# A change to a kernel

A Trainium2 kernel in Tile. Each change is traced through the code before it is run; then its result is given, and at the end why.

## The inputs

From the reference program:

~~~python
D_MODEL = 1024
BATCH = 1
SEQ = 256
DEPTH = 2
HEAD_DIM = 64
N_HEADS = D_MODEL // HEAD_DIM
MIX_WIDTH = N_HEADS * HEAD_DIM
N_MIXERS = 3
Q_BLOCK = 128
ROPE_THETA = 10000.0
EPS = 1e-6
NEG_INF = -1e30
BIG = 1e30
SCALE = HEAD_DIM ** -0.5
NSA_KV_HEADS = 4
NSA_CMP_LEN = 32
NSA_CMP_STRIDE = 16
NSA_SLC_LEN = 64
NSA_TOPK = 16
NSA_WINDOW = 512
NSA_Q_BLOCK = 64
A_IN = MIX_WIDTH + 6 * NSA_KV_HEADS * HEAD_DIM + 3 * N_HEADS + MIX_WIDTH
SWA_KV_HEADS = 2
SWA_WINDOW = 128
B_IN = MIX_WIDTH + 2 * SWA_KV_HEADS * HEAD_DIM + MIX_WIDTH
C_IN = 3 * MIX_WIDTH + N_HEADS + MIX_WIDTH
DEPTH_2 = 1
CHUNK = 64
N_META = 16
QBLK = 128
SB_HEADS = 8
SB_HEAD_DIM = D_MODEL // SB_HEADS
DF_HEADS = 8
DF_HEAD_DIM = D_MODEL // (2 * DF_HEADS)
SB_W = SB_HEADS * SB_HEAD_DIM
DF_QK_W = DF_HEADS * 2 * DF_HEAD_DIM
DF_V_W = DF_HEADS * 2 * DF_HEAD_DIM
IN_W = 3 * SB_W + 2 * DF_QK_W + DF_V_W
D_FF = -(-(8 * D_MODEL) // (3 * 256)) * 256
_drawn_inputs = setup_inputs
def setup_inputs(seed=0):
    out = dict(first_inputs(seed))
    for name, value in second_inputs(seed + 1).items():
        if name != "x":
            out[name + "_2"] = value
    return out
def setup_inputs(seed=0):
    import zlib
    import numpy as np
    out = dict(_drawn_inputs(seed))
    spreads = {}
    factors = {'norm_gains': 6.056,
     'a_q_gain': 8.0,
     'a_k_gain': 8.0,
     'a_cmp_pos': 3.177,
     'b_q_gain': 8.0,
     'b_k_gain': 8.0,
     'b_sinks': 64.0,
     'b_gate_2': 22.488,
     'lam_q1_2': 24.248,
     'subln_g_2': 71.064,
     'meta_2': 8.0,
     'norm_mix_g_2': 8.0,
     'w_gate_2': 4.451,
     'lam_k1_2': 7.657,
     'lam_q2_2': 8.0,
     'lam_k2_2': 8.0,
     'w_br_sb_2': 5.866,
     'norm_ffn_g_2': 8.0,
     'w_ffn_gate_2': 3.647,
     'w_ffn_up_2': 3.422,
     'w_ffn_down_2': 3.42}
    for name, (base, spread) in spreads.items():
        noise = np.random.default_rng([zlib.crc32(name.encode()), seed]).standard_normal(out[name].shape)
        drawn = base * np.exp(spread * noise) if base else spread * noise
        out[name] = jnp.asarray(drawn.astype(out[name].dtype))
    for name, factor in factors.items():
        out[name] = (out[name] * factor).astype(out[name].dtype)
    return out
~~~

## The kernel

This version passes the check below. Parts that the changes do not touch are left out, as marked.

~~~python
import math
from contextlib import ExitStack
import ml_dtypes
import numpy as np
import concourse.bass as bass
import concourse.tile as tile
from concourse import mybir
from concourse._compat import with_exitstack
F32 = mybir.dt.float32
F32R = mybir.dt.float32r
BF = mybir.dt.bfloat16
I32 = mybir.dt.int32
AF = mybir.ActivationFunctionType
OP = mybir.AluOpType
AX = mybir.AxisListType
PSUM = bass.MemoryType.PSUM
P = 128
D = 1024
T = 256
NM = 16
L = T + NM
KT = D // P
EPS = 1e-6
NEG = -1e30
FF = 2816
NF = FF // P
CH = 1024
RSQ = float(0x5F3759DF)
GI = {"q": 0, "kc": 1, "ks": 2, "kw": 3, "bq": 4, "bk": 5}
@with_exitstack
def tile_kernel(ctx: ExitStack, tc: tile.TileContext, A, out, stop=None):
    nc = tc.nc
    V, S, G, TE = nc.vector, nc.scalar, nc.gpsimd, nc.tensor
    cst = ctx.enter_context(tc.tile_pool(name="cst", bufs=1))
    wp = ctx.enter_context(tc.tile_pool(name="wp", bufs=4))
    ap_ = ctx.enter_context(tc.tile_pool(name="act", bufs=3))
    sm = ctx.enter_context(tc.tile_pool(name="small", bufs=2))
    pp = ctx.enter_context(tc.tile_pool(name="pp", bufs=1, space=PSUM))
    ctx.enter_context(tc.manual_schedule())
    def bank(shape=(P, 512)):
        return pp.tile(list(shape), F32, name="a", bufs=7)
    wst = A["wst"]
    NCHUNK = wst.shape[0]
    RAW, AHEAD = 4, 2
    raws, parts_ = [], []
    def load_w():
        i = len(raws)
        if i < NCHUNK:
            raws.append(wp.tile([P, CH], F32, name="wraw", bufs=RAW))
            nc.sync.dma_start(raws[i], wst[i])
    def split_w():
        i = len(parts_)
        if i < NCHUNK:
            hi = wp.tile([P, CH], F32R, name="whi", bufs=3)
            S.activation(hi, raws[i], AF.Copy)
            lo = wp.tile([P, CH], F32R, name="wlo", bufs=3)
            V.tensor_sub(lo, raws[i], hi.bitcast(F32))
            parts_.append((hi, lo))
            raws[i] = None
            load_w()
    wpos = [0]
    def next_w():
        i = wpos[0]
        wpos[0] += 1
        r = parts_[i]
        parts_[i] = None
        return r
    flight = []
    flags = set()
    def spawn(g, prio=5):
        flight.append([prio, g, 9])
    def sweep(lo, hi):
        for it in sorted([f for f in flight if lo <= f[2] < hi], key=lambda f: f[2]):
            try:
                p = next(it[1])
                it[0] = 5 if p is None else p
            except StopIteration:
                flight.remove(it)
    def step(mm=None, *then, split=True):
        for g in then:
            g()
        if mm is not None:
            mm()
        for f in flight:
            f[2] = f[0]
        sweep(0, 1)
        if mm is not None and split:
            split_w()
        sweep(1, 9)
    def drain(n=64):
        while flight and n:
            step()
            n -= 1
    def of(set_):
        return lambda kt: (set_[0][:, kt, :], set_[1][:, kt, :])
    def new_act(n=T):
        return (ap_.tile([P, KT, n], F32R, name="ah"), ap_.tile([P, KT, n], F32R, name="al"))
    def b_chunk(act, ps, k, nk, ncols=512, c0=0):
        def run():
            kts = CH // ncols
            hi, lo = next_w()
            for j in range(kts):
                kt = k * kts + j
                aH, aL = act(kt)
                wh = hi[:, j * ncols:(j + 1) * ncols]
                wl = lo[:, j * ncols:(j + 1) * ncols]
                for t in range(2):
                    o = ps[t][:, :ncols]
                    sl = slice(c0 + t * P, c0 + t * P + P)
                    TE.matmul(o, aH[:, sl], wh, start=kt == 0, stop=False)
                    TE.matmul(o, aH[:, sl], wl, start=False, stop=False)
                    TE.matmul(o, aL[:, sl], wh, start=False, stop=kt == nk - 1)
        return run
    def g_banks():
        return [bank() for _ in range(2)]
    def group_b(act, then=None, nk=KT, ncols=512, c0=0):
        ps = g_banks()
        n = nk // (CH // ncols)
        for k in range(n):
            if k == n - 1 and then is not None:
                step(b_chunk(act, ps, k, nk, ncols, c0))
                then(ps)
            else:
                step(b_chunk(act, ps, k, nk, ncols, c0))
    def a_half(act, o, cols, w, half):
        hi, lo = w
        for kt in range(4 * half, 4 * half + 4):
            aH, aL = act(kt)
            wh = hi[:, kt * P:(kt + 1) * P]
            wl = lo[:, kt * P:(kt + 1) * P]
            TE.matmul(o, wh, aH[:, cols], start=kt == 0, stop=False)
            TE.matmul(o, wh, aL[:, cols], start=False, stop=False)
            TE.matmul(o, wl, aH[:, cols], start=False, stop=kt == KT - 1)
    def a_chunk(act, o, cols):
        def run():
            w = next_w()
            a_half(act, o, cols, w, 0)
            a_half(act, o, cols, w, 1)
        return run
    gT = cst.tile([P, 4, KT], F32, name="gT")
    nc.scalar.dma_start(gT, A["gT"])
    xT = ap_.tile([P, KT, T], F32, name="ah")
# ... lines 143 to 149 left out
    x = cst.tile([P, 2, D], F32, name="x")
# ... lines 151 to 153 left out
    wk_cm = tc.tile_pool(name="wk1", bufs=2)
    wk = wk_cm.__enter__()
    ident = cst.tile([P, P], F32, name="ident")
    nc.gpsimd.dma_start(ident, A["ident"])
    pos_i = cst.tile([P, 2], I32, name="pos_i")
    nc.gpsimd.dma_start(pos_i, A["pos"])
    invf = cst.tile([P, 32], F32, name="invf")
    nc.gpsimd.dma_start(invf, A["invf"].to_broadcast([P, 32]))
    qkg = cst.tile([P, 6, 64], F32, name="qkg")
    nc.gpsimd.dma_start(qkg, A["qkg"][None, :, :].to_broadcast([P, 6, 64]))
    mask = wk.tile([P, 256], F32, name="mask", bufs=1)
    nc.gpsimd.dma_start(mask, A["mask"])
    cpos = cst.tile([P, 2, 16], F32, name="cpos")
    nc.gpsimd.dma_start(cpos, A["cpos"])
    cw1 = ap_.tile([P, 2, 16, 64], F32, name="al")
    cw2 = cst.tile([P, P], F32, name="cw2")
# ... lines 170 to 172 left out
    perm = cst.tile([P, P], F32, name="perm")
    nc.gpsimd.dma_start(perm, A["perm"])
    cm = cst.tile([P, 2, 2, 16], F32, name="cm")
    nc.gpsimd.dma_start(cm, A["cm"])
    gmask = cst.tile([64, 4], F32, name="gmask")
    nc.gpsimd.dma_start(gmask, A["gmask"])
    nc.gpsimd.dma_start(cw1, A["cw1"])
    def rsqrt_into(y, v, t, eng=G):
        eng.tensor_scalar(y.bitcast(I32), v.bitcast(I32), -0.5, RSQ, op0=OP.mult, op1=OP.add)
        for _ in range(3):
            eng.tensor_mul(t, y, y)
            eng.tensor_mul(t, t, v)
            eng.tensor_scalar(t, t, -0.5, 1.5, op0=OP.mult, op1=OP.add)
            eng.tensor_mul(y, y, t)
    def rms(ssq, n, width, keep=None, eng=G):
        v = sm.tile([P, 32], F32, name="rms_v")[:ssq.shape[0], :n]
        t = sm.tile([P, 32], F32, name="rsq_t")[:ssq.shape[0], :n]
        y = keep if keep is not None else sm.tile([P, 32], F32, name="rsq_y")[:ssq.shape[0], :n]
        eng.tensor_scalar(v, ssq, 1.0 / width, EPS, op0=OP.mult, op1=OP.add)
        rsqrt_into(y, v, t, eng)
        return y
    def bcast_row(rstd, dst, n):
        ps = bank()
        TE.matmul(ps[:, :n], rstd.to_broadcast([n, P]), ident[:n, :n], start=True, stop=True)
        V.tensor_copy(dst, ps[:, :n])
    junk = cst.tile([P, 512], BF, name="junk")
    def row_stats(piece, acc):
        S.activation(junk[:, :piece.shape[-1]], piece, AF.Square, accum_out=acc)
# ... lines 201 to 214 left out
    def q_stack(qn, p0, d):
        ps = bank((P, 2, T))
        for j in range(2):
            for t in range(2):
                TE.transpose(ps[:, j, t * P:(t + 1) * P],
                             qn[t][:, (p0 + j) * P:(p0 + j + 1) * P], ident)
        S.activation(d[0:64, :, 0, :], ps[0:64], AF.Copy)
        S.activation(d[64:128, :, 1, :], ps[64:128], AF.Copy)
        V.tensor_sub(d[64:128, :, 0, :], ps[0:64], d[0:64, :, 0, :].bitcast(F32))
        V.tensor_sub(d[0:64, :, 1, :], ps[64:128], d[64:128, :, 1, :].bitcast(F32))
    def k_stack(kn, h, kH, kL):
        ps = bank((P, 2, T))
        for j in range(2):
            for t in range(2):
                TE.transpose(ps[:, j, t * P:(t + 1) * P], kn[t][:, h + j, :], ident)
        S.activation(kH[:, h:h + 2, :], ps, AF.Copy)
        V.tensor_sub(kL[:, h:h + 2, :], ps, kH[:, h:h + 2, :].bitcast(F32))
    def tb(tab, t, a, b):
        return (tab[0][:, t, 0:a, None, :].to_broadcast([P, a, b, 64]),
                tab[1][:, t, 0:a, None, :].to_broadcast([P, a, b, 64]))
    def rope_mul(src, a, b, tab, t, t2):
        cb, sb = tb(tab, t, a, b)
        s4, t4 = (z.rearrange("p (a b d) -> p a b d", a=a, b=b) for z in (src, t2))
        V.tensor_mul(t4[:, :, :, 0:32], s4[:, :, :, 32:64], sb[:, :, :, 0:32])
        V.tensor_mul(t4[:, :, :, 32:64], s4[:, :, :, 0:32], sb[:, :, :, 32:64])
        G.tensor_mul(s4, s4, cb)
    def norm_group(ps, nh, a, b, tab, rs_row, kdst=None, qdst=None):
        n = nh * 64
        ssq = sm.tile([P, 2, 8], F32, name="ssqh")[:, :, :nh]
        ro = []
        for t in range(2):
            ro.append(wk.tile([P, 512], F32, name="qsrc", bufs=5)[:, :n])
            S.activation(ro[t], ps[t], AF.Copy, scale=rs_row[:, t:t + 1])
            sq = wk.tile([P, 512], F32, name="tmp", bufs=2)[:, :n]
            G.tensor_mul(sq, ro[t], ro[t])
            t2 = wk.tile([P, 512], F32, name="tmp", bufs=2)[:, :n]
            rope_mul(ro[t], a, b, tab, t, t2)
            V.tensor_reduce(ssq[:, t, :], sq.rearrange("p (h d) -> p h d", d=64), axis=AX.X, op=OP.add)
            V.tensor_add(ro[t], ro[t], t2)
            yield
        v = sm.tile([P, 2, 8], F32, name="vh")[:, :, :nh]
        y = sm.tile([P, 2, 8], F32, name="yh")[:, :, :nh]
        z = sm.tile([P, 2, 8], F32, name="zh")[:, :, :nh]
        G.tensor_scalar(v, ssq, 1.0 / 64, EPS, op0=OP.mult, op1=OP.add)
        rsqrt_into(y, v, z)
        yield
        res = []
        for t in range(2):
            o3 = ro[t].rearrange("p (h d) -> p h d", d=64)
            if kdst is not None:
                r = wk.tile([P, 8, 2, 64], F32, name="t4k", bufs=2)[:, :nh]
                V.tensor_mul(r, o3[:, :, None, :].to_broadcast([P, nh, 2, 64]),
                             y[:, t, :, None, None].to_broadcast([P, nh, 2, 64]))
                res.append(r.rearrange("p h e d -> p h (e d)"))
            else:
                V.tensor_mul(o3, o3, y[:, t, :, None].to_broadcast([P, nh, 64]))
                res.append(ro[t])
        yield
        if kdst is not None:
            for h in range(0, nh, 2):
                k_stack(res, h, *kdst)
                if h % 4 == 2:
                    yield
        else:
            qst, pair0 = qdst
            for p0 in range(0, nh // 2, 2):
                d = wk.tile([P, 2, 2, T], F32R, name="qst", bufs=4)
                qst[pair0 + p0] = d[:, 0]
                qst[pair0 + p0 + 1] = d[:, 1]
                q_stack(res, p0, d)
                yield
    ssq0 = sm.tile([P, 2, 2], F32, name="ssq0", bufs=1)
    a1 = new_act()
    for kt in range(KT):
# ... lines 289 to 291 left out
        if kt in (1, 3):
            split_w()
    act1 = of(a1)
    rstd = cst.tile([P, 2], F32, name="rstd0")
    hr = cst.tile([P, 2], F32, name="hr0")
    trig = cst.tile([P, 3, 2, 32], F32, name="trig")
    def rope_table(names):
        n = len(names)
        ct = wk.tile([P, 2, n, 64], F32, name="ct%d" % n, bufs=3 - n)
        st = wk.tile([P, 2, n, 64], F32, name="st%d" % n, bufs=3 - n)
# ... lines 302 to 309 left out
        return ct, st
    tabs = {}
    lam = cst.tile([P, 1], F32, name="lam")
    lam_init = 0.8 - 0.6 * math.exp(-0.3 * 0)
    def prepare():
        posf = sm.tile([P, 2], F32, name="rssq")
        G.tensor_copy(posf, pos_i)
        ang = wk.tile([P, 512], F32, name="tmp", bufs=2)[:, 0:128].rearrange("p (a t d) -> p a t d", a=2, t=2)
        rn = wk.tile([P, 512], F32, name="tmp", bufs=2)[:, 0:64].rearrange("p (t d) -> p t d", t=2)
        a0 = ang[:, 0]
        for t in range(2):
            G.tensor_scalar(a0[:, t, :], invf, posf[:, t:t + 1], None, op0=OP.mult)
        MAGIC = 1.5 * 2 ** 23
        c1 = 6.28125
        c2 = float((np.array([2 * math.pi - c1], np.float32).view(np.uint32)
                    & np.uint32(0xFFFFF000)).view(np.float32)[0])
        c3 = float(np.float32(2 * math.pi - c1 - c2))
        G.tensor_scalar(rn, a0, 1.0 / (2 * math.pi), MAGIC, op0=OP.mult, op1=OP.add)
        G.tensor_scalar(rn, rn, -MAGIC, None, op0=OP.add)
        yield
        for c in (c1, c2, c3):
            V.scalar_tensor_tensor(a0, rn, -c, a0, op0=OP.mult, op1=OP.add)
        V.tensor_scalar(ang[:, 1], a0, math.pi / 2, None, op0=OP.add)
        V.tensor_scalar(rn, ang[:, 1], math.pi, -2 * math.pi, op0=OP.is_gt, op1=OP.mult)
        V.tensor_add(ang[:, 1], ang[:, 1], rn)
        pi_lo = float(np.nextafter(np.float32(math.pi), np.float32(0)))
        V.tensor_scalar(ang, ang, pi_lo, -pi_lo, op0=OP.min, op1=OP.max)
        S.activation(trig[:, 0:2], ang, AF.Sin)
        V.tensor_scalar(trig[:, 2], trig[:, 0], -1.0, None, op0=OP.mult)
        tabs["c"] = rope_table([None])
        for t in range(2):
            for cg in range(2):
                row_stats(x[:, t, cg * 512:(cg + 1) * 512], ssq0[:, cg, t:t + 1])
        yield
        r = sm.tile([P, 2], F32, name="rssq")
        G.tensor_add(r, ssq0[:, 0, :], ssq0[:, 1, :])
        rms(r, 2, D, keep=rstd)
        G.tensor_scalar(hr, rstd, 0.5, None, op0=OP.mult)
        yield
        tabs["k"] = rope_table(["ks", "kw"])
        tabs["q"] = rope_table(["q"])
        lamv = wk.tile([P, 4, 64], F32, name="sm_f", bufs=1)
        nc.sync.dma_start(lamv, A["lamv"][None, :, :].to_broadcast([P, 4, 64]))
        for _ in range(4):
            yield
        lv = lamv.rearrange("p (a b) d -> p a b d", b=2)
        lp = lv[:, :, 0, :]
        G.tensor_mul(lp, lp, lv[:, :, 1, :])
        ls = sm.tile([P, 2], F32, name="rssq")
        V.tensor_reduce(ls, lp, axis=AX.X, op=OP.add)
        S.activation(ls, ls, AF.Exp)
        G.tensor_sub(lam, ls[:, 0:1], ls[:, 1:2])
        G.tensor_scalar(lam, lam, lam_init, None, op0=OP.add)
    kH = wk.tile([P, 8, T], F32R, name="kH", bufs=1)
    kL = wk.tile([P, 8, T], F32R, name="kL", bufs=1)
    VS = wk.tile([P, 2, 512], F32, name="VS", bufs=1)
    kcH = wk.tile([P, 64], F32R, name="kcH", bufs=1)
    kcL = wk.tile([P, 64], F32R, name="kcL", bufs=1)
    vbd = wk.tile([64, 4, 64], F32, name="vbd", bufs=1)
    gate = cst.tile([P, 2, 3, 16], F32, name="gate")
    def compress(ps):
        kv = []
        for t in range(2):
            o = wk.tile([P, 512], F32, name="qsrc", bufs=5)
            S.activation(o, ps[t], AF.Copy, scale=rstd[:, t:t + 1])
            t2 = wk.tile([P, 512], F32, name="tmp", bufs=2)[:, :256]
            rope_mul(o[:, :256], 1, 4, tabs["c"], t, t2)
            V.tensor_add(o[:, :256], o[:, :256], t2)
            kv.append(o)
        yield
        blks = []
        for kind in range(2):
# ... lines 382 to 386 left out
            kt2 = wk.tile([P, 4, P], F32, name="tmp", bufs=2)
# ... lines 388 to 396 left out
            blk = wk.tile([P, 16, 64], F32, name="t4k", bufs=2)
            G.memset(blk, 0.0)
            b4 = blk.rearrange("p j (g c) -> p g c j", g=4)
            for g in range(4):
                for h in range(2):
                    src = kt2[:, g, 8 * h:8 * h + 120].rearrange("p (c j) -> p c j", j=8)
                    G.tensor_add(b4[:, g, 0:15, 8 * h:8 * h + 8], src,
                                 cpos[:, kind, None, 8 * h:8 * h + 8].to_broadcast([P, 15, 8]))
            blks.append(blk)
            yield
        yield
        hid = bank()
        for kind in range(2):
            for j in range(16):
                TE.matmul(hid[0:64, kind * 64:kind * 64 + 64], blks[kind][:, j, :], cw1[:, kind, j, :],
                          start=j == 0, stop=j == 15)
        h0 = wk.tile([64, P], F32, name="h0", bufs=1)
        h1 = wk.tile([64, P], F32, name="h1", bufs=1)
        V.tensor_copy(h0, hid[0:64, 0:P])
        V.tensor_mul(h1, h0, h0)
        V.tensor_scalar(h1, h1, 0.044715, 1.0, op0=OP.mult, op1=OP.add)
        V.tensor_mul(h1, h1, h0)
        yield
        S.activation(h1, h1, AF.Tanh, scale=math.sqrt(2.0 / math.pi))
        V.tensor_scalar(h1, h1, 0.5, 0.5, op0=OP.mult, op1=OP.add)
        V.tensor_mul(h1, h1, h0)
        yield
        pt = bank()
        TE.transpose(pt[:, 0:64], h1, ident[0:64, 0:64])
        hT = wk.tile([P, 64], F32, name="sm_f", bufs=1)
        V.tensor_copy(hT, pt[:, 0:64])
        yield
        pt = bank()
        TE.matmul(pt[0:64, 0:P], hT, cw2, start=True, stop=True)
        V.tensor_copy(h1, pt[0:64, 0:P])
        cssq = sm.tile([64, 2], F32, name="oss")[:, 0:1]
        S.activation(h0[:, 0:64], h1[:, 0:64], AF.Square, accum_out=cssq)
        crs = rms(cssq, 1, 64)
        for g in range(4):
            V.tensor_scalar(vbd[:, g, :], h1[:, 64:128], gmask[:, g:g + 1], None, op0=OP.mult)
        yield
        yield
        kcd = wk.tile([64, 2, 64], F32, name="sm_f", bufs=1)
        for e in range(2):
            V.scalar_tensor_tensor(kcd[:, e, :], h1[:, 0:64], crs, qkg[0:64, GI["kc"], :],
                                   op0=OP.mult, op1=OP.mult)
        yield
        pt = bank()
        TE.transpose(pt[:, 0:64], kcd.rearrange("p e d -> p (e d)"), ident[0:64, 0:64])
        V.tensor_copy(kcH, pt[:, 0:64])
        V.tensor_sub(kcL, pt[:, 0:64], kcH.bitcast(F32))
        flags.add("compress")
    def values(ps):
        for t in range(2):
            S.activation(VS[:, t, :], ps[t], AF.Copy, scale=rstd[:, t:t + 1])
        flags.add("values")
        yield
    def branch_gates(pz):
        gl = wk.tile([48, T], F32, name="sm_f", bufs=1)
        S.activation(gl, pz[0:48, 0:T], AF.Copy)
        yield
        pt = bank()
        for t in range(2):
            TE.transpose(pt[:, 48 * t:48 * t + 48], gl[:, t * P:(t + 1) * P], ident[0:48, 0:48])
            S.activation(gate[:, t].rearrange("p b h -> p (b h)"), pt[:, 48 * t:48 * t + 48], AF.Tanh,
                         scale=hr[:, t:t + 1])
        G.tensor_scalar(gate, gate, 0.5, 0.5, op0=OP.mult, op1=OP.add)
        flags.add("gates")
        yield
    PcT = {}
    def cmp_attend(half):
        while not {"compress", "gates"} <= flags or not all(4 * half + j in qst for j in range(4)):
            yield
        pc = bank((P, 2, 4, 2, 16))
        for h in range(8 * half, 8 * half + 8):
            g, r = divmod(h, 4)
            q = qst[h // 2][:, h % 2, :]
            for t in range(2):
                o = pc[:, t, r, g - 2 * half, :]
                TE.matmul(o, q[:, t * P:(t + 1) * P], kcH[:, g * 16:g * 16 + 16],
                          start=h == 8 * half and t == 0, stop=False, skip_group_check=True)
                TE.matmul(o, q[:, t * P:(t + 1) * P], kcL[:, g * 16:g * 16 + 16], start=False,
                          stop=h == 8 * half + 7 and t == 1, skip_group_check=True)
        s = wk.tile([P, 2, 8, 16], F32, name="cs", bufs=1)
        pc4 = pc.rearrange("p t r g c -> p t (r g) c")
        cmb = [cm[:, i, :, None, :].to_broadcast([P, 2, 8, 16]) for i in range(2)]
        V.tensor_add(s, pc4, cmb[0])
        mx = sm.tile([P, 2, 8], F32, name="cmx", bufs=1)
        V.tensor_reduce(mx, s, axis=AX.X, op=OP.max)
        G.tensor_sub(s, s, mx[:, :, :, None].to_broadcast([P, 2, 8, 16]))
        yield
        S.activation(s, s, AF.Exp, scale=0.125)
        ss = sm.tile([P, 2, 8], F32, name="css", bufs=1)
        V.tensor_reduce(ss, s, axis=AX.X, op=OP.add)
        V.reciprocal(ss, ss)
        gv = gate[:, :, 0, 8 * half:8 * half + 8].rearrange("p t (g r) -> p t r g", g=2)
        ssv = ss.rearrange("p t (r g) -> p t r g", g=2)
        V.tensor_mul(ssv, ssv, gv)
        G.tensor_mul(s, s, cmb[1])
        pz_ = wk.tile([P, 2, 4, 64], F32, name="pcz", bufs=1)
        G.memset(pz_, 0.0)
        for t in range(2):
            G.tensor_mul(pz_[:, t, :, 32 * half:32 * half + 32].rearrange("p r (g c) -> p r g c", g=2),
                         s[:, t].rearrange("p (r g) c -> p r g c", g=2),
                         ssv[:, t, :, :, None].to_broadcast([P, 4, 2, 16]))
        yield
        while half and unit["pv"] < 8:
            yield
        d = wk.tile([64, 4, T], F32, name="pcT", bufs=1)
        for r0 in range(0, 4, 2):
            pt = bank((P, 2, T))
            for j in range(2):
                for t in range(2):
                    TE.transpose(pt[0:64, j, t * P:(t + 1) * P], pz_[:, t, r0 + j, :], ident)
            S.activation(d[:, r0:r0 + 2, :], pt[0:64], AF.Copy)
        PcT[half] = d
        yield
    pos, unit = {}, {"sc": 0, "tr": 0, "pv": 0, "n": 0}
    def attend(u, lanes, score, m2, dst, cmp_h=None, sink=None):
        mx = sm.tile([P, 2, 2], F32, name="mx", bufs=3)
        nm = sm.tile([P, 2, 2], F32, name="nm", bufs=3)
        su = sm.tile([P, 2, 2], F32, name="su", bufs=3)
        pr = {}
        for t in range(2):
# ... lines 521 to 523 left out
            pr[t] = wk.tile([P, 2, nk], F32, name="pr_%d" % t, bufs=3)
# ... lines 525 to 528 left out
        if sink is not None:
            sk = sm.tile([P, 2, 2], F32, name="sk", bufs=3)
# ... lines 531 to 557 left out
        for b in range(2):
# ... lines 559 to 562 left out
            pT.append(wk.tile([P, 384], F32, name="pT", bufs=3))
            S.activation(pT[b], tp[:, 0:384], AF.Copy)
        yield 2
        while unit["pv"] != u or (cmp_h is not None and ("values" not in flags or cmp_h // 8 not in PcT)):
            yield 2
        unit["pv"] += 1
        for b, (vals, half, pair, first, last) in enumerate(lanes):
            if pair not in pos:
                pos[pair] = pp.tile([P, T], F32, name="pv", bufs=1)
# ... lines 572 to 577 left out
        if half == 1:
            ob = wk.tile([P, T], F32, name="ob", bufs=3)
# ... lines 580 to 583 left out
            f = wk.tile([P, T], F32, name="sm_f", bufs=1)
# ... lines 585 to 589 left out
    def starter(make, ready, total):
        def go():
            u = unit["n"]
            if u < total and ready(u) and unit["tr"] >= u - 2:
                spawn(make(u), 4)
                unit["n"] += 1
        return go
    def z_row(rstd):
        row = wk.tile([P, T], F32, name="rowb", bufs=1)
        for t in range(2):
            bcast_row(rstd[:, t:t + 1], row[:, t * P:(t + 1) * P], P)
        return row
    def silu_z(pz, row, f):
        zt = wk.tile([P, 2, T], F32, name="qsrc", bufs=5)
        V.tensor_mul(zt, pz, row[:, None, :].to_broadcast([P, 2, T]))
        sz = wk.tile([P, 2, T], F32, name="sz", bufs=3)
        S.activation(sz, zt, AF.Tanh, scale=0.5)
        G.tensor_scalar(zt, zt, 0.5, None, op0=OP.mult)
        V.scalar_tensor_tensor(sz, sz, 1.0, zt, op0=OP.add, op1=OP.mult)
        yield
        szs[f] = sz[:, 0, :]
        szs[f + 1] = sz[:, 1, :]
    def z_pair(act, row, f):
        pz = bank((P, 2, T))
        for j in range(2):
            step(a_chunk(act, pz[:, j, :], slice(0, T)))
        spawn(silu_z(pz, row, f))
    def residual(ps, cg, ssq):
        for t in range(2):
            xs = x[:, t, cg * 512:(cg + 1) * 512]
            V.tensor_add(xs, ps[t], xs)
            row_stats(xs, ssq[:, cg, t:t + 1])
    def finish_rows(ssq, keep, tiles=(0, 1)):
        v = sm.tile([P, 2], F32, name="fr_v")
        w = sm.tile([P, 2], F32, name="fr_w")
        c = slice(tiles[0], tiles[-1] + 1)
        V.tensor_add(v[:, c], ssq[:, 0, c], ssq[:, 1, c])
        V.tensor_scalar(v[:, c], v[:, c], 1.0 / D, EPS, op0=OP.mult, op1=OP.add)
        V.tensor_scalar(keep[:, c].bitcast(I32), v[:, c].bitcast(I32), -0.5, RSQ, op0=OP.mult, op1=OP.add)
        V.tensor_scalar(v[:, c], v[:, c], -0.5, None, op0=OP.mult)
        for _ in range(3):
            for t in tiles:
                k = keep[:, t:t + 1]
                V.scalar_tensor_tensor(w[:, t:t + 1], k, k, v[:, t:t + 1], op0=OP.mult, op1=OP.mult)
            for t in tiles:
                k = keep[:, t:t + 1]
                V.scalar_tensor_tensor(k, w[:, t:t + 1], 1.5, k, op0=OP.add, op1=OP.mult)
    def after_proj(ps, cg, ssq, nxt, gidx, c0, keep):
        residual(ps, cg, ssq)
        if cg == 1:
            finish_rows(ssq, keep)
        yield
        to_feat(x, cg, nxt, lambda kt: gT[:, gidx, kt:kt + 1], c0)
        yield
    OUT_ORDER = ((0, 0), (0, 1), (1, 0), (1, 1), (0, 2), (1, 2), (0, 3), (1, 3))
    def out_proj(act, nxt, gidx, c0=0, before=None):
        ssq = sm.tile([P, 2, 2], F32, name="ssq")
        keep = sm.tile([P, 2], F32, name="rstd", bufs=3)
        ps = [g_banks(), g_banks()]
        for cg, k in OUT_ORDER:
            if before is not None:
                before(cg, k)
            if k == 3:
                step(b_chunk(act, ps[cg], k, KT),
                     lambda: spawn(after_proj(ps[cg], cg, ssq, nxt, gidx, c0, keep)))
            else:
                step(b_chunk(act, ps[cg], k, KT))
        return keep
    qst, szs, pairs_done = {}, {}, set()
    spawn(prepare())
    group_b(act1, lambda ps: spawn(compress(ps)))
    group_b(act1, lambda ps: spawn(norm_group(ps, 8, 2, 4, tabs["k"], rstd, kdst=(kH, kL))))
    group_b(act1, lambda ps: spawn(norm_group(ps, 8, 1, 8, tabs["q"], rstd, qdst=(qst, 0))))
    group_b(act1, lambda ps: spawn(norm_group(ps, 8, 1, 8, tabs["q"], rstd, qdst=(qst, 4))))
    pz = bank()
    step(a_chunk(act1, pz[:, 0:T], slice(0, T)))
    spawn(branch_gates(pz))
    og = new_act()
    kHv = kH.rearrange("p (b g) t -> p b g t", b=2)
    kLv = kL.rearrange("p (b g) t -> p b g t", b=2)
    def head1(h):
        g, q = h // 4, qst[h // 2][:, h % 2, :]
        def score(t, nk, pv):
            TE.matmul(pv, q[:, t * P:(t + 1) * P], kHv[:, :, g, 0:nk], start=True, stop=False)
            TE.matmul(pv, q[:, t * P:(t + 1) * P], kLv[:, :, g, 0:nk], start=False, stop=True)
        lanes = [(lambda t, b=b: VS[:, t, b * 256 + g * 64:b * 256 + g * 64 + 64], h % 2, h // 2, b == 0, False)
                 for b in range(2)]
        return attend(h, lanes, score, mask, og, cmp_h=h)
    start1 = starter(head1, lambda u: u // 2 in qst, 16)
    rowb = z_row(rstd)
    spawn(cmp_attend(0))
    ps = g_banks()
    for k in range(4):
        step(b_chunk(act1, ps, k, KT), start1)
    spawn(values(ps))
    def z1(f):
        pz = bank((P, 2, T))
        for j in range(2):
            step(a_chunk(act1, pz[:, j, :], slice(0, T)), start1)
        spawn(silu_z(pz, rowb, f))
    z1(0)
    z1(2)
    spawn(cmp_attend(1))
    z1(4)
    z1(6)
    a2 = new_act()
    def before(start):
        def go(cg, k):
            start()
            while not {2 * k, 2 * k + 1} <= pairs_done:
                step(None, start)
        return go
    rstd1 = out_proj(of(og), a2, 1, before=before(start1))
    if stop == "nsa":
        drain()
        nc.sync.dma_start(out.rearrange("o (t p) d -> p (o t) d", p=P), x)
        wk_cm.__exit__(None, None, None)
        return
    tabs["bk"] = rope_table(["bk"])
    tabs["bq"] = rope_table(["bq"])
    sinkb = cst.tile([P, 16], F32, name="sinkb")
    nc.gpsimd.dma_start(sinkb, A["sinks"].to_broadcast([P, 16]))
    maskw = wk.tile([P, 256], F32, name="mask", bufs=1)
    nc.gpsimd.dma_start(maskw, A["maskw"])
    mT = wk.tile([P, KT, NM], F32, name="mT", bufs=1)
    nc.gpsimd.dma_start(mT, A["metaT"])
    bH = wk.tile([P, 2, T], F32R, name="kH", bufs=1)
    bL = wk.tile([P, 2, T], F32R, name="kL", bufs=1)
    VB = wk.tile([P, 2, P], F32, name="VS", bufs=1)
    act2 = of(a2)
    qst.clear()
    szs.clear()
    pairs_done.clear()
    unit.update(sc=0, tr=0, pv=0, n=0)
    row = cst.tile([P, L], F32, name="row")
    xn = new_act(L)
    def first2(ps):
        spawn(norm_group([p[:, 0:P] for p in ps], 2, 1, 2, tabs["bk"], rstd1, kdst=(bH, bL)))
        for t in range(2):
            S.activation(VB[:, t, :], ps[t][:, P:2 * P], AF.Copy, scale=rstd1[:, t:t + 1])
        spawn(norm_group([p[:, 2 * P:4 * P] for p in ps], 4, 1, 4, tabs["bq"], rstd1, qdst=(qst, 0)))
    def meta_part():
        mf = wk.tile([P, KT, NM], F32, name="mf", bufs=1)
        G.tensor_mul(mf, mT, gT[:, 2, :, None].to_broadcast([P, KT, NM]))
        G.tensor_copy(xn[0][:, :, 0:NM], mf)
        G.tensor_sub(xn[1][:, :, 0:NM], mf, xn[0][:, :, 0:NM].bitcast(F32))
        sq = wk.tile([P, KT, NM], F32, name="mf", bufs=1)
        G.tensor_mul(sq, mT, mT)
        one = wk.tile([P, P], F32, name="sm_f", bufs=1)
        G.memset(one, 1.0)
        yield
        yield
# ... lines 742 to 744 left out
        mssq = sm.tile([P, NM], F32, name="mssq", bufs=1)
        V.tensor_copy(mssq, pt[:, 0:NM])
        rms(mssq, NM, D, keep=row[:, 0:NM])
        yield
    og2 = new_act()
    def pair2(i):
        g = i // 4
        def score(t, nk, pv):
            for e in range(2):
                q = qst[i][:, e, t * P:(t + 1) * P]
                TE.matmul(pv[:, e, :], q, bH[:, g, 0:nk], start=e == 0, stop=False, skip_group_check=True)
                TE.matmul(pv[:, e, :], q, bL[:, g, 0:nk], start=False, stop=e == 1, skip_group_check=True)
        lanes = [(lambda t: VB[:, t, g * 64:g * 64 + 64], e, i, True, True) for e in range(2)]
        return attend(i, lanes, score, maskw, og2, sink=sinkb[:, 2 * i:2 * i + 2])
    start2 = starter(pair2, lambda u: u in qst, 8)
    group_b(act2, first2)
    rowb = z_row(rstd1)
    spawn(meta_part())
    group_b(act2, lambda ps: spawn(norm_group(ps, 8, 1, 8, tabs["bq"], rstd1, qdst=(qst, 2))))
    ps = g_banks()
    for k in range(2):
        step(b_chunk(act2, ps, k, KT, 256), start2)
    spawn(norm_group([p[:, 0:256] for p in ps], 4, 1, 4, tabs["bq"], rstd1, qdst=(qst, 6)))
    def z2(f):
        pz = bank((P, 2, T))
        for j in range(2):
            step(a_chunk(act2, pz[:, j, :], slice(0, T)), start2)
        spawn(silu_z(pz, rowb, f))
    for f in range(0, 8, 2):
# ... lines 774 to 781 left out
    wk_cm = tc.tile_pool(name="wk2", bufs=2, reuse_waits="tile")
    wk = wk_cm.__enter__()
    ntri = wk.tile([P, P], F32, name="ntri", bufs=1)
    nc.sync.dma_start(ntri, A["ntri"])
    none_ = wk.tile([P, P], F32, name="none", bufs=1)
    G.memset(none_, -1.0)
    cb = wk.tile([P, 368], BF, name="cb", bufs=1)
    nc.sync.dma_start(cb, A["cb"])
    sbmb, identb = cb[:, 0:240], cb[:, 240:368]
    distm = wk.tile([P, 416], F32, name="distm", bufs=1)
    nc.sync.dma_start(distm, A["distm"])
    subg = wk.tile([P, 1], F32, name="subg", bufs=1)
    nc.sync.dma_start(subg, A["subg"])
    rowq = wk.tile([P, T], F32, name="rowq", bufs=1)
    def rows_part():
        for t in range(2):
            bcast_row(rstd2[:, t:t + 1], row[:, NM + t * P:NM + (t + 1) * P], P)
        G.tensor_scalar(rowq, row[:, NM:L], P ** -0.5, None, op0=OP.mult)
        yield
    feats, tails = {}, {}
    def scaled(pz, rowb, n):
        f = wk.tile([P, L], F32, name="feat", bufs=3)[:, :n]
        V.tensor_mul(f, pz[:, :n], rowb)
        return f
    def key_part(key, pz, rowb, n, tag, ends):
        f = scaled(pz, rowb, n)
        if ends:
            e = wk.tile([P, NM], F32, name=tag + "e", bufs=4)
            G.tensor_copy(e, f[:, n - NM:n])
            tails[key] = e
        h = wk.tile([P, L], F32R, name=tag + "h", bufs=4)[:, :n]
        l = wk.tile([P, L], F32R, name=tag + "l", bufs=4)[:, :n]
        S.activation(h, f, AF.Copy)
        G.tensor_sub(l, f, h.bitcast(F32))
        feats[key] = (h, l)
        yield
    def value_part(key, pz):
# ... lines 819 to 824 left out
        v = wk.tile([P, 2, P], F32, name="fv", bufs=4)
        v2 = wk.tile([NM, P], F32, name="fv2", bufs=4)
# ... lines 827 to 833 left out
    def sb_ends(p):
        keys = [(n, 2 * p + j) for j in range(2) for n in ("sk", "sq")]
        while not all(k in tails for k in keys):
# ... lines 837 to 844 left out
        t2 = wk.tile([NM, 2, NM], F32, name="t2", bufs=2)
# ... lines 846 to 849 left out
        sp2 = wk.tile([NM, 2, NM], F32, name="sp2", bufs=2)
        V.scalar_tensor_tensor(sp2, z2, 0.0, t2, op0=OP.max, op1=OP.add)
        TE.matmul(z2, ntri[0:NM, 0:NM], sp2, start=False, stop=True, skip_group_check=True)
        ae = wk.tile([NM, 2, NM], F32, name="ae", bufs=2)
# ... lines 854 to 857 left out
    def sb_head(h):
        kh, kl = feats.pop(("sk", h))
        qh, ql = feats.pop(("sq", h))
        z = bank()[:, 0:400]
        for i, (o, kc, qc) in enumerate(((z[:, 0:T], slice(0, P), slice(0, T)),
                                         (z[:, T:400], slice(P, 2 * P), slice(112, T)))):
            TE.matmul(o, kh[:, kc], qh[:, qc], start=i == 0, stop=False, skip_group_check=True)
            TE.matmul(o, kh[:, kc], ql[:, qc], start=False, stop=False, skip_group_check=True)
# ... lines 866 to 868 left out
        a = wk.tile([P, 416], F32, name="a416", bufs=4)[:, :400]
# ... lines 870 to 873 left out
        sp = wk.tile([P, 416], F32, name="a416", bufs=4)[:, :400]
# ... lines 875 to 889 left out
        po = pp.tile([P, T], F32, name="pv", bufs=1)
# ... lines 891 to 897 left out
    def zero_part():
        for i in range(2):
            hz = wk.tile([P, 2, T], F32R, name="qzh%d" % i, bufs=1)
            lz = wk.tile([P, 2, T], F32R, name="qzl%d" % i, bufs=1)
            if i == 0:
                zero = wk.tile([P, T], F32, name="zero", bufs=1)
# ... lines 904 to 910 left out
    def df_query(h, pz):
        f = scaled(pz, row[:, NM:L], T)
        hz, lz = qz[h % 2]
        for e in range(2):
            sl = slice(64 * e, 64 * e + 64)
            S.activation(hz[sl, e, :], f[sl], AF.Copy)
            G.tensor_sub(lz[sl, e, :], f[sl], hz[sl, e, :].bitcast(F32))
        feats["dq", h] = (hz, lz)
        yield
    def df_head(h):
        kh, kl = feats.pop(("dk", h))
        hz, lz = feats.pop(("dq", h))
        bias = wk.tile([P, 416], F32, name="a416", bufs=4)
        G.tensor_scalar(bias, distm, 8.0 * 2.0 ** -(h + 1), None, op0=OP.mult)
        yield 4
        mx = sm.tile([P, 2, 2], F32, name="mx", bufs=3)
        nm = sm.tile([P, 2, 2], F32, name="nm", bufs=3)
        su = sm.tile([P, 2, 2], F32, name="su", bufs=3)
        ex = {}
        for t in range(2):
            nk, b0 = (144, 0) if t == 0 else (L, 144)
            for e in range(2):
                o = bank()[:, :nk]
                c = slice(t * P, (t + 1) * P)
                TE.matmul(o, hz[:, e, c], kh[:, :nk], start=True, stop=False)
                TE.matmul(o, hz[:, e, c], kl[:, :nk], start=False, stop=False)
                TE.matmul(o, lz[:, e, c], kh[:, :nk], start=False, stop=True)
                ex[t, e] = wk.tile([P, nk], F32, name="ex%d%d" % (t, e), bufs=2)
# ... lines 939 to 959 left out
        wT = wk.tile([P, 384], F32, name="wT", bufs=2)
# ... lines 961 to 964 left out
        wT2 = wk.tile([NM, 2 * P], F32, name="wT2", bufs=2)
# ... lines 966 to 970 left out
        od = pp.tile([P, 2, P], F32, name="pv", bufs=1)
# ... lines 972 to 976 left out
        on = wk.tile([P, 2, P], F32, name="on", bufs=2)
        S.activation(on, od, AF.Copy)
        yield
        oss = sm.tile([P, 2], F32, name="oss")
# ... lines 981 to 999 left out
    def pump():
        wait_[0] -= 1
        if jobs and wait_[0] <= 0 and jobs[0][0] in feats and jobs[0][1] in feats:
            a_, b_, f, h = jobs.pop(0)
            if f is sb_head and h % 2 == 0:
                spawn(sb_ends(h // 2), 4)
            spawn(f(h), 4)
            wait_[0] = 3
    held = []
    def a_block(cols, n, part, lead=None):
        if lead is None:
            pz = bank()
            step(a_chunk(actn, pz[:, :n], cols), pump)
        else:
            pz, w, hold = lead
            step(lambda: a_half(actn, pz[:, :n], cols, w, 1), pump)
            if hold:
                held.append(part(pz))
# ... lines 1018 to 1022 left out
    actn = of(xn)
    full, own = slice(0, L), slice(NM, L)
    lead = [(bank(), next_w()) for _ in range(2)]
    for pz, w in lead:
        def mm(pz=pz, w=w):
            a_half(actn, pz[:, :L], full, w, 0)
        step(mm, split=False)
    G.tensor_scalar(subg, subg, 1.0 - lam_init, None, op0=OP.mult)
    lead = [(pz, w, i == 0) for i, (pz, w) in enumerate(lead)]
    nc.scalar.preload_act_table_set("natural_log_exp_and_others")
    for p in range(4):
        for h in (2 * p, 2 * p + 1):
            a_block(full, L, lambda pz: key_part(("sk", h), pz, row, L, "k", True), lead.pop(0) if lead else None)
        for h in (2 * p, 2 * p + 1):
            a_block(own, T, lambda pz: key_part(("sq", h), pz, rowq, T, "q", True))
        for h in (2 * p, 2 * p + 1):
            a_block(full, L, lambda pz: value_part(("sv", h), pz))
        if p == 0:
            spawn(zero_part())
    for h in range(8):
        a_block(full, L, lambda pz: key_part(("dk", h), pz, row, L, "k", False))
        a_block(own, T, lambda pz: df_query(h, pz))
        a_block(full, L, lambda pz: value_part(("dv", h), pz))
    gt = wk.tile([P, 2, 2 * D], F32, name="gt", bufs=1)
    def gate_part(ps, cg, bg):
        for t in range(2):
            V.scalar_tensor_tensor(gt[:, t, cg * 512:(cg + 1) * 512], ps[t], rstd2[:, t:t + 1], bg,
                                   op0=OP.mult, op1=OP.add)
        yield
    for cg in range(4):
        bg = wk.tile([P, 512], F32, name="bg", bufs=2)
        nc.gpsimd.dma_start(bg, A["bgate"][:, cg * 512:(cg + 1) * 512].to_broadcast([P, 512]))
        ps = g_banks()
        for k in range(4):
            step(b_chunk(actn, ps, k, KT, c0=NM), pump)
        spawn(gate_part(ps, cg, bg))
    def tanh_part():
        while len(df_done) < 8:
            yield
        for cg in range(4):
            for t in range(2):
                sl = gt[:, t, cg * 512:(cg + 1) * 512]
                S.activation(sl, sl, AF.Tanh, scale=0.5)
            if cg % 2 == 1:
                yield
        flags.add("tanh")
    spawn(tanh_part())
    def ysb_part(ps, cg):
        while "tanh" not in flags:
            yield
        for t in range(2):
            g = gt[:, t, cg * 512:(cg + 1) * 512]
            V.scalar_tensor_tensor(g, g, 1.0, ps[t], op0=OP.add, op1=OP.mult)
        yield
    mg = new_act()
    def ydf_part(ps, cg):
        for t in range(2):
            g0 = gt[:, t, cg * 512:(cg + 1) * 512]
            g1 = gt[:, t, D + cg * 512:D + (cg + 1) * 512]
            V.scalar_tensor_tensor(g1, g1, 1.0, ps[t], op0=OP.add, op1=OP.mult)
            V.tensor_add(g0, g0, g1)
        yield
        to_feat(gt, cg, mg, lambda kt: 0.5)
        yield
    for cg in range(2):
        group_b(of(osb), lambda ps: spawn(ysb_part(ps, cg)))
    for cg in range(2):
        ps = g_banks()
        for k in range(4):
            if k == 3:
                step(b_chunk(of(odf), ps, k, KT), lambda: spawn(ydf_part(ps, cg)))
            else:
                step(b_chunk(of(odf), ps, k, KT))
    hn = new_act()
    rstd3 = out_proj(of(mg), hn, 3)
# ... lines 1098 to 1103 left out
    wk = ctx.enter_context(tc.tile_pool(name="wk3", bufs=2, reuse_waits="tile"))
    ps = g_banks()
    for k in range(2):
        step(b_chunk(of(hn), ps, k, KT))
    fing = wk.tile([P, D], F32, name="fing", bufs=1)
    nc.gpsimd.dma_start(fing, A["fing"].to_broadcast([P, D]))
    hr3 = sm.tile([P, 2], F32, name="hr3", bufs=1)
    G.tensor_scalar(hr3, rstd3, 0.5, None, op0=OP.mult)
    c3_ = sm.tile([P, 2], F32, name="c3", bufs=1)
    G.tensor_mul(c3_, rstd3, hr3)
    aT = [new_act() for _ in range(2)]
    aT.append((wk.tile([P, KT, T], F32R, name="ah3", bufs=1), wk.tile([P, KT, T], F32R, name="al3", bufs=1)))
    def silu_part(ps, i):
        th = []
        for t in range(2):
            v = wk.tile([P, 256], F32, name="th", bufs=4)
# ... lines 1120 to 1133 left out
    for i in range(11):
        if i > 0:
            ps = g_banks()
        for k in range(2 if i == 0 else 0, 4):
            step(b_chunk(of(hn), ps, k, KT))
        spawn(silu_part(ps, i))
    ssq = sm.tile([P, 2, 2], F32, name="ssq")
    acta = lambda kt: of(aT[kt // KT])(kt % KT)
    for cg in range(2):
        ps = g_banks()
        for k in range(11):
            step(b_chunk(acta, ps, k, NF))
        residual(ps, cg, ssq)
    drain()
    r = sm.tile([P, 2], F32, name="rstd", bufs=3)
    finish_rows(ssq, r)
    for t in range(2):
        y = wk.tile([P, D], F32, name="y")
        V.scalar_tensor_tensor(y, x[:, t, :], r[:, t:t + 1], fing, op0=OP.mult, op1=OP.mult)
        nc.sync.dma_start(out[0, t * P:(t + 1) * P, :], y)
def _chunks(w):
    k, n = w.shape
    kts = CH // n
    return np.ascontiguousarray(w.reshape(k // P // kts, kts, P, n).transpose(0, 2, 1, 3)).reshape(-1, P, CH)
def _layout(i):
# ... lines 1159 to 1163 left out
    a["xT"] = np.ascontiguousarray(x.T.reshape(KT, P, T).transpose(1, 0, 2))
    meta = np.asarray(i["meta_2"])
    a["metaT"] = np.ascontiguousarray(meta.T.reshape(KT, P, NM).transpose(1, 0, 2))
    a["pos"] = np.ascontiguousarray(np.asarray(i["positions"])[0].reshape(2, P).T.astype(np.int32))
    g = np.stack([np.asarray(i["norm_gains"])[0], np.asarray(i["norm_gains"])[1],
                  np.asarray(i["norm_mix_g_2"])[0], np.asarray(i["norm_ffn_g_2"])[0]])
    a["gT"] = np.ascontiguousarray(g.reshape(4, KT, P).transpose(2, 0, 1))
    a["qkg"] = np.concatenate([np.asarray(i["a_q_gain"]), np.asarray(i["a_k_gain"])[0],
                               np.asarray(i["b_q_gain"]), np.asarray(i["b_k_gain"])], 0)
    cp = np.asarray(i["a_cmp_pos"])[0]
    a["cpos"] = np.ascontiguousarray(cp.reshape(2, 16, 2, 64).transpose(2, 3, 0, 1).reshape(P, 2, 16))
    w1 = np.asarray(i["a_cmp_w1"])[0].reshape(2, 16, 2, 64, 64)
    a["cw1"] = np.ascontiguousarray(w1.transpose(2, 3, 0, 1, 4).reshape(P, 2, 16, 64))
    a["cw2"] = np.ascontiguousarray(np.asarray(i["a_cmp_w2"])[0])
    a["sinks"] = np.asarray(i["b_sinks"])
    a["lamv"] = np.concatenate([np.asarray(i[n]) for n in ("lam_q1_2", "lam_k1_2", "lam_q2_2", "lam_k2_2")], 0)
    a["subg"] = np.ascontiguousarray(np.asarray(i["subln_g_2"])[0][:, None])
    a["bgate"] = np.asarray(i["b_gate_2"])
    a["fing"] = np.asarray(i["norm_final_g_2"])[None, :]
    a["ident"] = np.eye(P, dtype=f)
    inv = (10000.0 ** (-np.arange(32, dtype=np.float64) * 2.0 / 64)).astype(f)
    a["invf"] = inv[None, :]
    q, k = np.arange(P)[:, None], np.arange(P)[None, :]
    a["mask"] = np.concatenate([np.zeros((P, P)), np.where(k <= q, 0.0, NEG)], 1).astype(f)
    a["maskw"] = np.concatenate([np.where(k > q, 0.0, NEG), np.where(k <= q, 0.0, NEG)], 1).astype(f)
    pm = np.zeros((P, P), f)
    pm[np.arange(P), (np.arange(P) % 2) * 64 + np.arange(P) // 2] = 1.0
    a["perm"] = pm
    t = np.arange(T).reshape(2, P).T[:, :, None]
    c = np.arange(16)[None, None, :]
    ok = (16 * c + 31 <= t) & (c < 15)
    a["cm"] = np.ascontiguousarray(np.stack([np.where(ok, 0.0, NEG), np.where(ok, 1.0, 0.0)], 1).astype(f))
    r = np.arange(64)
    a["gmask"] = ((r[:, None] // 16 == np.arange(4)[None, :]) & (r[:, None] % 16 < 15)).astype(f)
    a["ntri"] = np.where(q >= k, -1.0, 0.0).astype(f)
    c112 = np.arange(112)[None, :]
    sbm = np.concatenate([np.where(q >= 16 + c112, NEG, 0.0), np.where(q >= k, NEG, 0.0)], 1).astype(f)
    sbm[0:NM, P - NM:P] = np.where(np.arange(NM)[:, None] >= np.arange(NM)[None, :], NEG, 0.0)
    a["cb"] = np.concatenate([sbm, np.eye(P)], 1).astype(ml_dtypes.bfloat16)
    pos = np.arange(L)
    cid = np.where(pos < NM, 0, (pos - NM) // 64 + 1)
    parts = []
    for t_, nk in ((0, 144), (1, L)):
        qp = NM + t_ * P + np.arange(P)
        d = -np.abs(qp[:, None] - pos[None, :nk]).astype(f)
        parts.append(np.where(cid[None, :nk] <= cid[qp][:, None], d, -1e32))
    a["distm"] = np.concatenate(parts, 1).astype(f)
    ws = []
    aw = np.asarray(i["a_w_in"])[0]
    cols = lambda w, *rs: np.concatenate([w[:, lo:hi] for lo, hi in rs], 1)
    def put(w):
        ws.append(_chunks(w))
    def put_out(w):
        c = [_chunks(w[:, 512 * j:512 * j + 512]) for j in range(2)]
        for cg, k in ((0, 0), (0, 1), (1, 0), (1, 1), (0, 2), (1, 2), (0, 3), (1, 3)):
            ws.append(c[cg][k:k + 1])
    put(aw[:, 1024:1536])
    put(cols(aw, (1536, 1792), (2048, 2304)))
    put(aw[:, 0:512])
    put(aw[:, 512:1024])
    put(np.concatenate([aw[:, 2560:2608], np.zeros((D, 80), f)], 1))
    put(cols(aw, (1792, 2048), (2304, 2560)))
    for j in range(8):
        put(aw[:, 2608 + j * P:2608 + (j + 1) * P])
    put_out(np.asarray(i["a_w_out"])[0])
    bw = np.asarray(i["b_w_in"])[0]
    put(cols(bw, (1024, 1280), (0, 256)))
    put(bw[:, 256:768])
    put(bw[:, 768:1024])
    for j in range(8):
        put(bw[:, 1280 + j * P:1280 + (j + 1) * P])
    put_out(np.asarray(i["b_w_out"])[0])
    w2 = np.asarray(i["w_in_2"])[0]
    blkc = lambda b: w2[:, b * P:(b + 1) * P]
    for pair in range(4):
        for base in (8, 0, 16):
            for h in range(2):
                put(blkc(base + 2 * pair + h))
    for h in range(8):
        for base in (32, 24, 40):
            put(blkc(base + h))
    for nm in ("w_gate_2", "w_br_sb_2", "w_br_df_2"):
        w = np.asarray(i[nm])[0]
        for c_ in range(w.shape[1] // 512):
            put(w[:, c_ * 512:(c_ + 1) * 512])
    put_out(np.asarray(i["w_out_2"])[0])
    wg, wu = np.asarray(i["w_ffn_gate_2"])[0], np.asarray(i["w_ffn_up_2"])[0]
    for c_ in range(11):
        put(np.concatenate([wg[:, c_ * 256:(c_ + 1) * 256], wu[:, c_ * 256:(c_ + 1) * 256]], 1))
    wd = np.asarray(i["w_ffn_down_2"])[0]
    put(wd[:, 0:512])
    put(wd[:, 512:1024])
    a["wst"] = np.concatenate(ws, 0)
    return {k: np.ascontiguousarray(v) for k, v in a.items()}
def kernel(**inputs):
    import concourse.bacc as _bacc
    from concourse.bass_utils import run_bass_kernel_spmd as _run
    lay = _layout(inputs)
    nc = _bacc.Bacc("TRN2", target_bir_lowering=False, num_devices=1)
    arrays, args = {}, {}
    for name, a in lay.items():
        arrays[f"in_{name}_dram"] = a
        args[name] = nc.dram_tensor(f"in_{name}_dram", a.shape, mybir.dt.from_np(a.dtype), kind="ExternalInput").ap()
    out = nc.dram_tensor("out_0_dram", (1, T, D), F32, kind="ExternalOutput").ap()
    with tile.TileContext(nc) as tc:
        tile_kernel(tc, args, out)
    r = _run(nc, [arrays], core_ids=[0])
    return r.results[0]["out_0_dram"]
~~~

## The check

Each version is built for the chip and then run in the instruction-level simulator with its race detector on. The run must end, and the outputs must be finite and agree with the reference within bounds. A version can fail by a data race, a semaphore race, a deadlock, NaN or inf, wrong values, a read of memory that it has not written, or a refusal by the build. The simulator fills memory that was never written with NaN and refuses most reads of bytes that still belong to an earlier tile. Tile gives a tile its slot at its first write; tiles of one tag take their slots in the order in which the code first writes them, while other ready work may be reordered; a deadlock over slots is found when the kernel is built. The race detector takes semaphore waits and drains, with what follows from them, as order. Queue order serves between TensorE's matmuls and transposes, except in the row-tile case below; on another engine it does not order a compute instruction's write after an earlier compute instruction's read, whatever the distance. It also counts as data races, when nothing orders them, two engines on one PSUM bank and 32-partition quadrant, reads included; two matmuls from different row tiles of one tiling mode into one bank and quadrant; and two Pool instructions in which different Q7 cores both read or both write the same 16 partitions, the cores being counted from each operand's start partition. A wait on an engine's compute instruction covers its earlier compute instructions. Most reads of SBUF or PSUM bytes last written under another tensor's name are refused, padding included.

## Change 1, to the kernel above

~~~diff
--- before.py
+++ after.py
@@ -452,7 +452,7 @@
         flags.add("values")
         yield
     def branch_gates(pz):
-        gl = wk.tile([48, T], F32, name="sm_f", bufs=1)
+        gl = wk.tile([48, T], F32, name="cs", bufs=1)
         S.activation(gl, pz[0:48, 0:T], AF.Copy)
         yield
         pt = bank()
@@ -656,14 +656,6 @@
                 step(b_chunk(act, ps[cg], k, KT))
         return keep
     qst, szs, pairs_done = {}, {}, set()
-    spawn(prepare())
-    group_b(act1, lambda ps: spawn(compress(ps)))
-    group_b(act1, lambda ps: spawn(norm_group(ps, 8, 2, 4, tabs["k"], rstd, kdst=(kH, kL))))
-    group_b(act1, lambda ps: spawn(norm_group(ps, 8, 1, 8, tabs["q"], rstd, qdst=(qst, 0))))
-    group_b(act1, lambda ps: spawn(norm_group(ps, 8, 1, 8, tabs["q"], rstd, qdst=(qst, 4))))
-    pz = bank()
-    step(a_chunk(act1, pz[:, 0:T], slice(0, T)))
-    spawn(branch_gates(pz))
     og = new_act()
     kHv = kH.rearrange("p (b g) t -> p b g t", b=2)
     kLv = kL.rearrange("p (b g) t -> p b g t", b=2)
@@ -676,12 +668,20 @@
                  for b in range(2)]
         return attend(h, lanes, score, mask, og, cmp_h=h)
     start1 = starter(head1, lambda u: u // 2 in qst, 16)
+    spawn(prepare())
+    group_b(act1, lambda ps: spawn(compress(ps)))
+    pz = bank()
+    step(a_chunk(act1, pz[:, 0:T], slice(0, T)))
+    spawn(branch_gates(pz))
+    group_b(act1, lambda ps: spawn(norm_group(ps, 8, 2, 4, tabs["k"], rstd, kdst=(kH, kL))))
+    group_b(act1, lambda ps: spawn(values(ps)))
+    group_b(act1, lambda ps: spawn(norm_group(ps, 8, 1, 8, tabs["q"], rstd, qdst=(qst, 0))))
     rowb = z_row(rstd)
     spawn(cmp_attend(0))
     ps = g_banks()
     for k in range(4):
         step(b_chunk(act1, ps, k, KT), start1)
-    spawn(values(ps))
+    spawn(norm_group(ps, 8, 1, 8, tabs["q"], rstd, qdst=(qst, 4)))
     def z1(f):
         pz = bank((P, 2, T))
         for j in range(2):
@@ -1218,11 +1218,11 @@
         for cg, k in ((0, 0), (0, 1), (1, 0), (1, 1), (0, 2), (1, 2), (0, 3), (1, 3)):
             ws.append(c[cg][k:k + 1])
     put(aw[:, 1024:1536])
+    put(np.concatenate([aw[:, 2560:2608], np.zeros((D, 80), f)], 1))
     put(cols(aw, (1536, 1792), (2048, 2304)))
+    put(cols(aw, (1792, 2048), (2304, 2560)))
     put(aw[:, 0:512])
     put(aw[:, 512:1024])
-    put(np.concatenate([aw[:, 2560:2608], np.zeros((D, 80), f)], 1))
-    put(cols(aw, (1792, 2048), (2304, 2560)))
     for j in range(8):
         put(aw[:, 2608 + j * P:2608 + (j + 1) * P])
     put_out(np.asarray(i["a_w_out"])[0])
~~~

### Trace

1. The hunks in the diff's order.
   - `gl` moves from tag `sm_f` (bufs=1) to tag `cs` (bufs=1).
   - The projections from `spawn(prepare())` to `branch_gates` move below `start1`. Their order becomes compress, gates, keys, values, q0; z_row and `cmp_attend(0)` follow.
   - The loop with `start1` now feeds the second q `norm_group` instead of `values`.
   - `_layout` reorders the `put` calls of the first mixer.

2. Weight stream. Does each `next_w()` get its own columns? The new `put` order is 1024:1536 (4 chunks), the padded gate block (128 columns, `kts` = 8, 1 chunk), ks/kw (4), vs/vw (4), 0:512 (4), 512:1024 (4). The code consumes compress 4, `a_chunk` 1, keys 4, values 4, q0 4, loop 4. The orders agree, and 21 chunks are used before `z1`, as before.

3. Step numbers, with one `next` per flight in each step. Compress takes steps 1-4, gates 5, keys 6-9, values 10-13, q0 14-17, q4 18-21, `z1` 22-29. `prepare` writes `rstd` and `hr` in step 3, and `tabs["k"]`, `tabs["q"]` and the `lamv` load in step 4. `compress` reads `rstd` in step 5, and `branch_gates` reads `hr` in step 7. The `tabs` lookups happen when the lambdas run, after steps 9, 17 and 21. Every producer comes first.

4. `sm_f`, one slot. `lamv` is written in step 4 and read in step 8 after four yields. A `gl` in `sm_f` would be written in step 6, between them; tag `cs` avoids that. On the printed yields `hT` comes at about step 11 and `kcd` at 14, each read one step later. Attend's `f` follows. No tile is overtaken.

5. `cs`, one slot. `gl` is 256 fp32 = 1024 B per partition; `s` is 2·8·16 fp32 = 1024 B, so nothing grows. `gl` is written in step 6 and transposed in step 7. The first `s` needs `"gates"`, which is set after those transposes. `V.tensor_add(s, pc4, cmb[0])` writes all of `s` before any read, so no stale bytes are met.

6. Other tags.
   - `t4k`: the two `blk` tiles are read about step 9, and the keys' `r` tiles are written in step 13.
   - `tmp`: keys use it in 10-11, q0 in 18-19, q4 in 22-23, each within a segment.
   - `qsrc`, five slots: compress 2, keys 2, q0 2, q4 2, then `zt` at 24, 26, 28, 30. The `zt` of step 26 may need q0's slot, whose last `q_stack` is step 23; that of step 30 may need q4's, finished in step 27.
   - `qst`: four tiles, four slots.

7. PSUM. At step 22 q4's two banks, `pz` and a `q_stack` bank are live, under seven. At steps 10-11 keys and values hold four. Tile's waits keep bank reuse ordered.

8. Names. `kHv` and `og` are now formed before their tiles are written, but a slice is symbolic; `ang` is likewise sliced and rearranged before its first write. `values` sets its flag in step 14, and `kH`/`kL` are complete by step 15, before any head.

9. Attention starts later. `qst[0]` appears in step 22, so head 0 spawns in 23; formerly 18. `cmp_attend(0)` runs its segments in 23, 24, 25, and `PcT[0]` exists after 25. Does the wait cycle? `compress`, `gates` and `values` are all set, so no flag is missing. `cmp_attend(1)` gets `qst[4..7]` by step 27, with `s` and `pcz` of half 0 finished in 25.

10. `sz` has three slots and four tiles. The fourth is written in step 30 by `S.activation(sz, zt, AF.Tanh, scale=0.5)`. It needs the readers of `szs[0]` and `szs[1]`, presumably heads 0-3, already emitted. If a head transposes in its third segment, heads spawn at 23, 24, 25, 26 and head 3 reaches PV near step 29. So step 30 is just in time. A longer attend would close a slot cycle. The deciding lines of `attend` are left out, so this is not settled.

11. Weighing. Streams, flags, tags and banks agree in the printed code. The riskiest new access, `gl` in `cs`, is closed by the `"gates"` test in `cmp_attend`. The remaining danger is a deadlock on `sz`, possible but not shown. The forecast is a pass, with deadlock the main alternative.

Verdict before the run: it passes the check (chance of passing: 62 in 100).

### Result

The version passed the check.

## Why change 1 passed

A near version deadlocked:

~~~text
DeadlockException: Deadlock detected!
Tile wraw_364 (needed by I-365, InstDMACopy from kernel.py::50) is waiting for a slot of tag 'wraw' (without tag= or offset=, a tile's tag is its name) of pool 'wp' (bufs=4); all of that tag's slots are held by wraw_207, wraw_244, wraw_281, wraw_330.
Tile sm_f_386 (needed by I-387, InstActivation from kernel.py::456) is waiting for a slot of tag 'sm_f' (without tag= or offset=, a tile's tag is its name) of pool 'wk1' (bufs=1); all of that tag's slots are held by sm_f_299.
If the tiles on a line above must be live at the same time, raise bufs= for their tag or give some of them another tag.
  line 1268, in kernel: with tile.TileContext(nc) as tc:
~~~

From that version to this one:

~~~diff
--- before.py
+++ after.py
@@ -453,5 +453,5 @@
         yield
     def branch_gates(pz):
-        gl = wk.tile([48, T], F32, name="sm_f", bufs=1)
+        gl = wk.tile([48, T], F32, name="cs", bufs=1)
         S.activation(gl, pz[0:48, 0:T], AF.Copy)
         yield
~~~

The riskiest line is `gl = wk.tile([48, T], F32, name="cs", bufs=1)`. The move brings `branch_gates` forward, so `gl` is written in step 6. The one `sm_f` slot then holds `lamv`, loaded in step 4; its readers `G.tensor_mul(lp, lp, lv[:, :, 1, :])` and `V.tensor_reduce(ls, lp, ...)` come in step 8, after four yields.

The near version differs only in that tag. Its message has `sm_f_386`, needed by activation I-387, waiting while `sm_f_299`, likely `lamv`, holds the only slot. The cycle likely closes through code order: step 7's `G.tensor_scalar(gate, gate, ...)` stands before `lamv`'s Pool reader and needs `gate`, which the scalar engine writes only after `gl`. The `wraw_364` line is likely a consequence; the message does not say what holds those four tiles.

In `cs` the first `s` comes only after `"gates"` is set, behind the transposes that read `gl`. The earlier kernel wrote `gl` in step 18, after `lamv` was read. The one-slot rule comes from `bufs=1` and the message. The build deadlock gave no program; a chip run of the passing version is not run.

The trace in hindsight. Step 4 decided it: it placed a `gl` in `sm_f` between the write of `lamv` in step 4 and its read in step 8, which is the near version's deadlock. It did not trace the ring through Pool and the scalar engine. Step 5 closed the new tag with the `"gates"` test.

Step 3 is false in "The `tabs` lookups happen when the lambdas run, after steps 9, 17 and 21": after 21 the lookup is a direct call, `spawn(norm_group(ps, 8, 1, 8, tabs["q"], rstd, qdst=(qst, 4)))`; the conclusion stands.

Step 10 rested on left-out lines of `attend` and a guess at its segments; the pass shows that the fourth `sz` write closes no slot cycle in the build.

To carry over. When a generator is moved earlier among interleaved generators, check for each one-slot tag it writes whether the tile already there still has readers emitted in later steps, and whether those readers stand behind work that needs the new tile.
